# A change to a kernel

A Trainium2 kernel in raw Bass. Each change is traced through the code before it is run; then its result is given, and at the end why.

## The inputs

From the reference program:

~~~python
D_MODEL = 1024
BATCH = 1
SEQ = 512
DEPTH = 2
MIX_WIDTH = D_MODEL
GM_GROUPS = 4
GM_DIM = MIX_WIDTH // 2 // GM_GROUPS
GM_W = GM_GROUPS * GM_DIM
GM_CHUNK = 128
ML_HEADS = 4
ML_DIM = MIX_WIDTH // 2 // ML_HEADS
ML_W = ML_HEADS * ML_DIM
ML_CHUNK = 128
CONV_WIDTH = 4
EV_IN = 2 * GM_W + 4 * ML_W + 2 * ML_HEADS
MLA_HEADS = 8
QK_NOPE = 128
QK_ROPE = 64
V_DIM = 128
Q_LORA = 512
KV_LORA = 256
ROPE_THETA = 10000.0
Q_BLOCK = 128
OD_IN = Q_LORA + KV_LORA + QK_ROPE
PEER_HEADS = 8
N_KEYS = 128
N_EXPERTS = N_KEYS * N_KEYS
PEER_TOPK = 16
PEER_QDIM = 256
PEER_HALF = PEER_QDIM // 2
PEER_BLOCK = 512
EPS = 1e-6
kernel_name = "hybrid_sgu_mlstm_mla_peer_trunk"
_drawn_inputs = setup_inputs
def setup_inputs(seed: int = 0) -> dict:
    key = jax.random.key(seed)
    ks = jax.random.split(key, 28)
    ne = (DEPTH + 1) // 2
    no = DEPTH // 2
    nrm = lambda k, shape, scale: jax.random.normal(k, shape, jnp.float32) * scale
    gain = lambda k, shape: 1.0 + 0.01 * jax.random.normal(k, shape, jnp.float32)
    return {
        "x": jax.random.normal(ks[0], (BATCH, SEQ, D_MODEL), jnp.float32),
        "norm_mix": gain(ks[1], (DEPTH, D_MODEL)),
        "norm_ffn": gain(ks[2], (DEPTH, D_MODEL)),
        "norm_final": gain(ks[3], (D_MODEL,)),
        "ev_w_in": nrm(ks[4], (ne, D_MODEL, EV_IN), D_MODEL ** -0.5),
        "ev_gm_v_gain": gain(ks[5], (ne, GM_W)),
        "ev_gm_ws": nrm(ks[6], (ne, GM_GROUPS, GM_CHUNK, GM_CHUNK), GM_CHUNK ** -0.5),
        "ev_gm_b": gain(ks[7], (ne, GM_GROUPS, GM_CHUNK)),
        "ev_conv_w": nrm(ks[8], (ne, CONV_WIDTH, 2 * ML_W), CONV_WIDTH ** -0.5),
        "ev_conv_b": nrm(ks[9], (ne, 2 * ML_W), 0.01),
        "ev_i_bias": nrm(ks[10], (ne, ML_HEADS), 0.01),
        "ev_f_bias": 3.0 + 0.5 * jax.random.normal(ks[11], (ne, ML_HEADS), jnp.float32),
        "ev_h_gain": gain(ks[12], (ne, ML_W)),
        "ev_w_out": nrm(ks[13], (ne, MIX_WIDTH, D_MODEL), MIX_WIDTH ** -0.5),
        "od_w_in": nrm(ks[14], (no, D_MODEL, OD_IN), D_MODEL ** -0.5),
        "od_q_gain": gain(ks[15], (no, Q_LORA)),
        "od_kv_gain": gain(ks[16], (no, KV_LORA)),
        "od_w_uq": nrm(ks[17], (no, Q_LORA, MLA_HEADS * (QK_NOPE + QK_ROPE)), Q_LORA ** -0.5),
        "od_w_ukv": nrm(ks[18], (no, KV_LORA, MLA_HEADS * (QK_NOPE + V_DIM)), KV_LORA ** -0.5),
        "od_w_out": nrm(ks[19], (no, MLA_HEADS * V_DIM, D_MODEL), (MLA_HEADS * V_DIM) ** -0.5),
        "peer_w_q": nrm(ks[20], (DEPTH, D_MODEL, PEER_HEADS * PEER_QDIM), D_MODEL ** -0.5),
        "peer_keys": nrm(ks[21], (DEPTH, PEER_HEADS, 2, N_KEYS, PEER_HALF), PEER_HALF ** -0.5),
        "peer_u": nrm(ks[22], (DEPTH, N_EXPERTS, D_MODEL), D_MODEL ** -0.5),
        "peer_v": nrm(ks[23], (DEPTH, N_EXPERTS, D_MODEL), (PEER_HEADS * PEER_TOPK) ** -0.5),
    }
def setup_inputs(seed=0):
    import zlib
    import numpy as np
    out = dict(_drawn_inputs(seed))
    spreads = {}
    factors = {'norm_mix': 5.636,
     'norm_ffn': 64.0,
     'norm_final': 35.824,
     'ev_gm_v_gain': 27.556,
     'ev_gm_b': 21.531,
     'ev_conv_b': 64.0,
     'ev_i_bias': 64.0,
     'ev_h_gain': 64.0,
     'od_q_gain': 27.772,
     'od_kv_gain': 30.058}
    for name, (base, spread) in spreads.items():
        noise = np.random.default_rng([zlib.crc32(name.encode()), seed]).standard_normal(out[name].shape)
        drawn = base * np.exp(spread * noise) if base else spread * noise
        out[name] = __import__('jax').numpy.asarray(drawn.astype(out[name].dtype))
    for name, factor in factors.items():
        out[name] = (out[name] * factor).astype(out[name].dtype)
    return out
~~~

## The kernel

This version passes the check below. Parts that the changes do not touch are left out, as marked.

~~~python
from contextlib import ExitStack
import concourse.bass as bass
from concourse import mybir
import numpy as np
F32 = mybir.dt.float32
F32R = mybir.dt.float32r
BF16 = mybir.dt.bfloat16
U32 = mybir.dt.uint32
I32 = mybir.dt.int32
ALU = mybir.AluOpType
ACT = mybir.ActivationFunctionType
AX = mybir.AxisListType
P = 128
D = 1024
KT = D // P
T = 512
TT = T // P
EPS = 1e-6
G_N, G_D = 4, 128
H_E, D_E = 4, 128
MIX = G_N * G_D
CONV = 4
H_A, NOPE, ROPE, V_D = 8, 128, 64, 128
Q_LORA, KV_LORA = 512, 256
A_SCALE = float(np.float32((NOPE + ROPE) ** -0.5))
# ... lines 26 to 33 stand in the diff
class Chain:
    def __init__(self, eng, sem, base=0):
        self.eng, self.sem, self.base, self.n = eng, sem, base, 0
    def mark(self, ins):
        self.n += 1
        ins.then_inc(self.sem, 1)
    def then(self, ins):
        self.mark(ins)
        self.eng.wait_ge(self.sem, self.base + self.n)
    def then_pass(self, ins, passed):
        self.then(ins)
        self.eng.sem_inc(passed, 1)
# ... lines 46 to 51 left out
class Stage:
# ... lines 53 to 59 left out
    def sb(self, name, shape, dt=F32):
        return self.ctx.enter_context(self.nc.sbuf_tensor(f"{self.name}_{name}", shape, dt))
    def sb_split(self, name, shape):
        at = (self.nc.sbuf_base + 31) // 32 * 32
# ... lines 64 to 66 left out
    def sem(self, name):
        s = self.nc.alloc_semaphore(f"{self.name}_{name}")
        SEMAPHORES.append(s)
        return s
# ... lines 71 to 80 left out
def constants(nc, K, ins):
    with Stage(nc, "const") as st:
        loaded, made = st.sem("loaded"), st.sem("made")
        with nc.Block() as block:
            @block.sync
            def _(sp):
                sp.dma_start(K["X"][:], ins["x"].rearrange("a (c p) d -> p (a c) d", p=P)).then_inc(loaded, 16)
                sp.wait_ge(loaded, 16)
            @block.gpsimd
            def _(pool):
# ... lines 91 to 94 left out
                pool.iota(K["iota_i"][:], [[1, KEYS]], base=0, channel_multiplier=0).then_inc(made, 1)
                pool.wait_ge(made, 1)
                pool.tensor_copy(K["iota"][:], K["iota_i"][:])
                pool.affine_select(out=K["ident"][:], in_=K["ident"][:], compare_op=ALU.not_equal, fill=1.0,
                                   base=0, pattern=[[-1, P]], channel_multiplier=1)
                pool.affine_select(out=K["sel"][:], in_=K["sel"][:], compare_op=ALU.not_equal, fill=1.0,
                                   base=0, pattern=[[-1, H_E], [0, P]], channel_multiplier=1).then_inc(made, 1)
                pool.wait_ge(made, 2)
def norm_transpose(nc, K, name, gain, xT=None, split=None, ahead=None):
    X, ident = K["X"], K["ident"]
    HALF = TT // 2
    with Stage(nc, name) as st:
# ... lines 107 to 115 left out
        with nc.Block() as block:
# ... lines 117 to 122 left out
            def _(act):
                for c in range(HALF):
                    act.activation(sq[:, c], X[:, c], ACT.Square, accum_out=ss[:, c:c + 1]).then_inc(squared, 1)
# ... lines 126 to 129 left out
                for c in range(HALF, TT):
                    act.activation(xs[:, c], X[:, c], ACT.Copy, scale=y[:, c:c + 1]).then_inc(scaled_act, 1)
# ... lines 132 to 138 left out
            def _(dve):
# ... lines 140 to 145 left out
                for c in range(HALF):
                    dve.tensor_scalar(xs[:, c], X[:, c], y[:, c:c + 1], None, ALU.mult).then_inc(scaled, 1)
# ... lines 148 to 164 left out
def final_norm(nc, K, gain, out):
    X = K["X"]
    with Stage(nc, "fin") as st:
# ... lines 168 to 172 left out
        with nc.Block() as block:
            @block.scalar
            def _(act):
                for c in range(TT):
                    if c >= 2:
                        act.wait_ge(squared, c - 1)
                    act.activation(sq[:, c % 2], X[:, c], ACT.Square, accum_out=ss[:, c:c + 1]).then_inc(squared, 1)
# ... lines 180 to 196 left out
            def _(sp):
                sp.dma_start(grow[:], gain.to_broadcast([P, D])).then_inc(gain_in, 16)
# ... lines 199 to 202 left out
class OutputWeights:
    def __init__(self, nc, st, name, src, top):
        self.src = src
# ... lines 206 to 212 left out
    def load(self, sp):
        half = KT // 2
        for n in range(2):
            ks = slice(n * half, (n + 1) * half)
            sp.dma_start(self.raw[:, ks], self.src[:, ks]).then_inc(self.loaded[n], 16)
# ... lines 218 to 220 left out
    def take_rest(self, pool, k):
        pool.wait_ge(self.copied, k + 1)
        high, rest = self.split
        pool.tensor_tensor(rest[:, k], self.raw[:, k], as_f32(high[:, k]), ALU.subtract)
def project_out(nc, K, name, w, cat=None, split=None):
    X, ident = K["X"], K["ident"]
    wh, wl = w
    turn = cat is not None
    with Stage(nc, name) as st:
# ... lines 230 to 232 left out
        with nc.Block() as block:
# ... lines 234 to 255 left out
            def _(dve):
                if turn:
                    for k in range(KT):
                        dve.wait_ge(c_high, k + 1)
                        dve.tensor_tensor(cl[:, k], bank[k][:], as_f32(ch[:, k]), ALU.subtract).then_inc(c_rest, 1)
                for b in range(BLOCKS):
                    xb = X[:, b // 2, b % 2 * 512:(b % 2 + 1) * 512]
                    dve.wait_ge(made, b + 1)
                    dve.tensor_tensor(xb, xb, bank[b][:], ALU.add)
def load_head(sp, buf, ins, h):
    sp.dma_start(buf["wq"][:, h % 2], ins["wq"][h]).then_inc(buf["w_in"][h % 2], 16)
    sp.dma_start(buf["keys"][:, h % 2], ins["keys"][h]).then_inc(buf["k_in"][h % 2], 16)
def peer_retrieve(nc, K, name, buf, ins, x, pair_i, pair_j, pair_g, limit):
# ... lines 269 to 275 stand in the diff
        S = st.sb("S", [P, 2, M, KEYS])
        S2 = st.sb("S2", [P, M, KEYS])
        top = st.sb("top", [P, M, TOPK])
        top_u = st.sb("top_u", [P, M, TOPK], U32)
        top_n = st.sb("top_n", [P, 2, M, TOPK])
        cand = st.sb("cand", [P, TT, CAND])
        cand2 = st.sb("cand2", [P, TT, CAND])
        code = st.sb("code", [P, 2, TT, CAND])
# ... lines 284 to 293 stand in the diff
        num = st.sb("num", [P, TT, H_P])
        ci = st.sb("ci", [P, TT, PAIRS], I32)
        cj = st.sb("cj", [P, TT, PAIRS], I32)
        assert nc.sbuf_base <= limit, "the pair tables would be overwritten"
        bank = st.banks(8)
# ... lines 299 to 329 stand in the diff
                        sp.wait_ge(q_made, i * 2 + (u - 1))
                        sp.dma_start(wq[:, u], ins["wq"][bass.ds(h, 1)].rearrange("a p k q -> p (a k) q")).then_inc(w_in[u], 16)
                        sp.wait_ge(s_made, i * 2 + (u - 1))
# ... lines 333 to 366 stand in the diff
                number(0, H_P - 2)
                part(0, H_P - 2)
                choose(1, H_P - 3)
                number(1, H_P - 1)
                choose(0, H_P - 2)
# ... lines 372 to 383 stand in the diff
                    last.then_inc(q_made, 1)
                def scores(u, h):
                    pe.wait_ge(k_in[u], h * 8 + (16 - 8 * u))
                    pe.wait_ge(q_out, h + 1)
                    pe.wait_ge(s_free, h + 1)
                    for s in range(2):
                        for c in range(TT):
# ... lines 391 to 397 stand in the diff
                for n, src in enumerate((K["tab_i"], K["tab_j"], K["tab_g"])):
                    pe.wait_ge(ready, n + 1)
                    for c in range(TT):
                        last = pe.transpose(bank[n][:, c * P:(c + 1) * P], src[:, c], ident[:])
                    last.then_inc(turned, 1)
            @block.scalar
            def _(act):
                act.sem_inc(q_free, 2)
                act.sem_inc(s_free, 2)
                def query(u, h):
                    act.wait_ge(q_made, h + 1)
                    act.activation(qT[:, u, 0], bank[2 * u][:], ACT.Copy)
                    act.activation(qT[:, u, 1], bank[2 * u + 1][:], ACT.Copy).then_inc(q_out, 1)
                    act.wait_ge(q_out, h + 1)
                    act.sem_inc(q_free, 1)
                def scores(u, h):
                    act.wait_ge(s_made, h + 1)
                    act.wait_ge(ranked, h + 1)
                    act.activation(S[:, u, 0:TT], bank[4 + 2 * u][:].rearrange("p (c n) -> p c n", c=TT), ACT.Copy)
                    act.activation(S[:, u, TT:M], bank[5 + 2 * u][:].rearrange("p (c n) -> p c n", c=TT),
                                   ACT.Copy).then_inc(s_out, 1)
                    act.wait_ge(s_out, h + 1)
                    act.sem_inc(s_free, 1)
                def mark(u, h):
                    act.wait_ge(parted, h + 1)
                    act.activation(apart[:, u], apart[:, u], ACT.Abs).then_inc(absed, 1)
                    act.wait_ge(absed, h + 1)
                    act.activation(apart[:, u], apart[:, u], ACT.Relu, scale=-1.0, bias=K["one"][:, 0:1]).then_inc(marked, 1)
                def copy_high(u, h):
                    act.wait_ge(w_in[u], h * 8 + (16 - 8 * u))
                    for half in range(2):
                        ks = slice(half * KT // 2, (half + 1) * KT // 2)
                        act.activation(wq_high[:, u, ks], wq[:, u, ks], ACT.Copy).then_inc(w_high, 1)
# ... lines 431 to 440 left out
                with act.Fori(1, H_P // 2 - 1) as i:
                    for u in range(2):
                        head(u, i * 2 + u)
                head(0, H_P - 2)
                head(1, H_P - 1)
                mark(0, H_P - 2)
                act.wait_ge(expd, 1)
                act.activation(big[:], big[:], ACT.Exp).then_inc(expd, 1)
                for n, dst in enumerate((pair_i, pair_j, pair_g)):
                    act.wait_ge(turned, n + 1)
                    act.activation(dst[:], bank[n][:], ACT.Copy).then_inc(spread, 1)
            @block.vector
# ... lines 453 to 461 stand in the diff
                    dve.sem_inc(passed, 1)
                    for m in range(M):
                        last = dve.max(top[:, m, 0:8], S[:, u, m])
                    own.then_pass(last, passed)
                    for m in range(M):
                        dve.match_replace(S2[:, m], top[:, m, 0:8], S[:, u, m], NEG)
                        last = dve.max_index(top_u[:, m, 0:8], top[:, m, 0:8], S[:, u, m])
                    own.then_pass(last, passed)
                    for m in range(M):
                        last = dve.max(top[:, m, 8:16], S2[:, m])
                    own.then_pass(last, passed)
                    for m in range(M):
# ... lines 474 to 486 stand in the diff
                    for c in range(TT):
                        dve.match_replace(cand2[:, c], best[:, c, 0:8], cand[:, c], NEG)
                        last = dve.max_index(at_u[:, c, 0:8], best[:, c, 0:8], cand[:, c])
                    own.then_pass(last, passed)
                    for c in range(TT):
                        last = dve.max(best[:, c, 8:16], cand2[:, c])
                    own.then_pass(last, passed)
                    for c in range(TT):
                        last = dve.max_index(at_u[:, c, 8:16], best[:, c, 8:16], cand2[:, c])
                    own.then(last)
                    if not isinstance(h, int) or h >= 2:
                        dve.wait_ge(parted, h - 1)
                    dve.tensor_copy(at[:, u], at_u[:]).then_inc(located, 1)
                    own.then(dve.tensor_copy(val[:, :, bass.ds(h, 1)].rearrange("p c a k -> p c (a k)"), best[:]))
# ... lines 501 to 525 stand in the diff
                own.then(dve.tensor_copy(K["tab_i"][:], cj[:]))
                dve.sem_inc(ready, 1)
                own.then(dve.scalar_tensor_tensor(out=K["tab_j"][:], in0=K["tab_i"][:], scalar=-float(KEYS), in1=codf,
                                                  op0=ALU.mult, op1=ALU.add))
                dve.sem_inc(ready, 1)
                dve.wait_ge(expd, 2)
                own.then(dve.tensor_reduce(num[:], big[:], AX.X, ALU.add))
                own.then(dve.reciprocal(num[:], num[:]))
                own.then(dve.tensor_tensor(K["tab_g"][:].rearrange("p c (h k) -> p c h k", h=H_P), big[:],
                                           num[:].unsqueeze(3).to_broadcast([P, TT, H_P, TOPK]), ALU.mult))
                dve.sem_inc(ready, 1)
def peer_mix(nc, K, name, u_dram, v_dram, g_dram, xh, xl, arena, pair_i, pair_j, pair_g):
    X = K["X"]
# ... lines 539 to 541 left out
    iota = K["iota"]
    KB = 1024
    with Stage(nc, name) as st:
        st.sb("arena", [P, 152 * KB // 4])
        def at(n, shape, kb, dt=F32):
# ... lines 547 to 575 left out
        with nc.Block() as block:
            @block.sync
            def _(sp):
                def rows(t, g, c):
                    return t[bass.ds(g * GROUP + 2 * c, 2)].rearrange("j p n -> p j n")
                for c in range(TT):
                    if c == TT - 1:
                        sp.wait_ge(stored[0], 32)
                        for n in range(2):
                            sp.dma_start(u_raw[:, 2 * n:2 * n + 2], rows(u_dram, 0, n)).then_inc(u_in[n], 16)
                        for n in range(2):
                            sp.dma_start(v_raw[:, 2 * n:2 * n + 2], rows(v_dram, 0, n)).then_inc(v_in[n], 16)
# ... lines 588 to 592 left out
                for c in range(2):
                    sp.wait_ge(u_rest, 2 * c + 2)
                    sp.dma_start(u_raw[:, 2 * c:2 * c + 2], rows(u_dram, 1, c)).then_inc(u_in[c], 16)
                def step(g, par):
                    vg, ug, gg = (sp.snap(g * GROUP + k * GROUP) if not isinstance(g, int) else g * GROUP + k * GROUP for k in (1, 3, 2))
                    for c in range(2):
                        if has(g, 1) and has(g, 0):
                            src = v_dram[bass.ds(vg + 2 * c, 2)].rearrange("j p n -> p j n")
                            sp.wait_ge(v_rest, g * GROUP + (2 * c + 2))
                            sp.dma_start(v_raw[:, 2 * c:2 * c + 2], src).then_inc(v_in[c], 16)
                        if has(g, 3):
                            src = u_dram[bass.ds(ug + 2 * c, 2)].rearrange("j p n -> p j n")
                            sp.wait_ge(u_rest, g * GROUP + (2 * GROUP + 2 * c + 2))
                            sp.dma_start(u_raw[:, 2 * c:2 * c + 2], src).then_inc(u_in[c], 16)
                    if has(g, 2) and has(g, 0):
                        src = g_dram[bass.ds(gg, GROUP)].rearrange("j p n -> p j n")
                        sp.wait_ge(weighed, g * GROUP + GROUP)
                        sp.dma_start(gate[:, par], src).then_inc(g_in[par], 16)
                steps(sp, step)
            @block.gpsimd
            def _(pool):
                for c in range(TT):
                    with pool.Fori(0, HALVES) as i:
                        for u in range(2):
                            t0 = i * (2 * BT) + (c * P + u * BT)
                            pool.wait_ge(hot, i * 4 + (2 * (c * NB + u) + 1))
                            pool.tensor_tensor(hot_j[:, u], hot_j[:, u],
                                               pair_g[:, bass.ds(t0, BT)].unsqueeze(2).to_broadcast([P, BT, KEYS]), ALU.mult).then_inc(gated, 1)
# ... lines 621 to 663 left out
            def _(dve):
                for c in range(TT):
                    with dve.Fori(0, HALVES) as i:
                        for u in range(2):
                            t0 = i * (2 * BT) + (c * P + u * BT)
                            dve.wait_ge(spread, i * 2 + (c * NB + u + 1))
                            dve.tensor_tensor(hot_j[:, u], iota[:].unsqueeze(1).to_broadcast([P, BT, KEYS]),
                                              pair_j[:, bass.ds(t0, BT)].unsqueeze(2).to_broadcast([P, BT, KEYS]), ALU.is_equal).then_inc(hot, 1)
                            dve.tensor_tensor(hot_i[:, u], iota[:].unsqueeze(1).to_broadcast([P, BT, KEYS]),
                                              pair_i[:, bass.ds(t0, BT)].unsqueeze(2).to_broadcast([P, BT, KEYS]), ALU.is_equal).then_inc(hot, 1)
                for s in range(GROUP):
                    dve.wait_ge(u_high, s + 1)
                    dve.tensor_tensor(ul[:, s], u_raw[:, s], uh[:, s].bitcast(F32), ALU.subtract).then_inc(u_rest, 1)
                def step(g, par):
                    for s in range(GROUP):
                        e = g * GROUP + s
                        if has(g, 0):
                            dve.wait_ge(v_high, e + 1)
                            dve.tensor_tensor(vl[:, s], v_raw[:, s], vh[:, s].bitcast(F32), ALU.subtract).then_inc(v_rest, 1)
# ... lines 683 to 690 left out
                        if has(g, 2):
                            dve.wait_ge(u_high, e + (2 * GROUP + 1))
                            dve.tensor_tensor(ul[:, s], u_raw[:, s], uh[:, s].bitcast(F32), ALU.subtract).then_inc(u_rest, 1)
                        if has(g, 1):
                            dve.wait_ge(a_high, e + (GROUP + 1))
                            dve.tensor_tensor(al[:, 1 - par, s], act_raw[:, s], ah[:, 1 - par, s].bitcast(F32),
                                              ALU.subtract).then_inc(a_rest, 1)
                    if has(g, 0):
                        for b in range(BLOCKS):
                            xb = X[:, b // 2, (b % 2) * 512:(b % 2 + 1) * 512]
                            dve.wait_ge(made, g * BLOCKS + (b + 1))
                            dve.tensor_tensor(xb, xb, bank[b % 4][:], ALU.add).then_inc(added, 1)
                steps(dve, step)
            @block.tensor
            def _(pe):
# ... lines 706 to 717 left out
                def step(g, par):
                    if has(g, 1):
                        for s in range(GROUP):
# ... lines 721 to 724 left out
                            for k in range(KT):
                                hi, lo = uh[:, s, k * P:(k + 1) * P], ul[:, s, k * P:(k + 1) * P]
# ... lines 727 to 730 left out
                    if has(g, 0):
                        pe.wait_ge(a_rest, g * GROUP + GROUP)
                        pe.wait_ge(v_rest, g * GROUP + GROUP)
                        for b in range(BLOCKS):
# ... lines 735 to 737 left out
                            for s in range(GROUP):
                                hi, lo = ah[:, par, s, tok], al[:, par, s, tok]
# ... lines 740 to 744 left out
def peer(nc, K, layer, ins, g_dram):
    name = f"peer{layer}"
    with Stage(nc, name) as st:
        xh, xl = st.sb("xh", [P, KT, T], F32R), st.sb("xl", [P, KT, T], F32R)
        arena = (nc.sbuf_base + 31) // 32 * 32
        pair_i, pair_j, pair_g = (
            nc.alloc_sbuf_tensor_at(f"{name}_{n}", [P, T], F32, offset=arena + (144 + 2 * i) * 1024)
            for i, n in enumerate(("pair_i", "pair_j", "pair_g")))
        with Stage(nc, name + "x") as sx:
            for n in ("tab_i", "tab_j", "tab_g"):
                K[n] = sx.sb(n, [P, TT, PAIRS])
# ... lines 756 to 762 stand in the diff
            norm_transpose(nc, K, name + "n", ins["norm_ffn_c"][layer], split=(xh, xl), ahead=first_heads)
            peer_retrieve(nc, K, name + "r", buf, own, (xh, xl), pair_i, pair_j, pair_g,
                          limit=arena + 144 * 1024)
        peer_mix(nc, K, name + "e", ins["peer_u_l"][layer], ins["peer_v_l"][layer], g_dram, xh, xl,
                 arena, pair_i, pair_j, pair_g)
def even_mixer(nc, K, ins):
    with Stage(nc, "ev") as st:
        top = nc.sbuf_usable_end // 32 * 32 - TT * 2 * MIX * 4
        cat = nc.alloc_sbuf_tensor_at("ev_cat", [P, TT, 2 * MIX], F32, offset=top)
        w_out = OutputWeights(nc, st, "ev", ins["ev_w_out_l"], top)
        with Stage(nc, "evi") as si:
            B = {
# ... lines 775 to 794 left out
def even_project(nc, K, ins, x, W, B):
    QK = 2 * H_E
# ... lines 797 to 799 left out
    with Stage(nc, "evp") as st:
# ... lines 801 to 808 left out
        w_high, w_rest, g_high, g_rest = (st.sem(n) for n in ("w_high", "w_rest", "g_high", "g_rest"))
        step, silued, fed, expd, logged = (st.sem(n) for n in ("step", "silued", "fed", "expd", "logged"))
        first_item = [0, 4] + [QK + 1 + n * TT for n in range(4)]
        with nc.Block() as block:
# ... lines 813 to 823 left out
            def _(pe):
                for n in range(ITEMS):
# ... lines 826 to 832 left out
                    for k in range(KT):
                        flags = (k == 0, k == KT - 1)
                        xk = (x[0][:, k], x[1][:, k])
                        if n in first_item:
                            pe.wait_ge(w_rest, KT * first_item.index(n) + k + 1)
# ... lines 838 to 848 left out
            def block_free(eng, b):
                if b >= 2:
                    eng.wait_ge(made, first_item[b - 1])
            @block.vector
            def _(dve):
                own = Chain(dve, step)
                qk = B["qk"]
                def rest(b):
                    for k in range(KT):
                        dve.wait_ge(w_high, KT * b + k + 1)
                        dve.tensor_tensor(wl[:, b % 2, k], raw[:, k], wh[:, b % 2, k].bitcast(F32), ALU.subtract).then_inc(w_rest, 1)
# ... lines 860 to 873 left out
                dve.tensor_tensor(gl[:], wg[:], as_f32(gh[:]), ALU.subtract).then_inc(g_rest, 1)
# ... lines 875 to 882 left out
                dve.tensor_scalar(lin[:, 0], gate[FQ:FQ + H_E, :], bias[FQ:FQ + H_E, 0:1], None, ALU.add).then_inc(by_dve, 1)
# ... lines 884 to 898 left out
            def _(act):
                def high(b):
                    act.wait_ge(w_in, 16 * (b + 1))
                    block_free(act, b)
                    for k in range(KT):
                        act.activation(wh[:, b % 2, k], raw[:, k], ACT.Copy).then_inc(w_high, 1)
# ... lines 905 to 913 left out
                for n in range(4 * TT):
                    b, c = n // TT, n % TT
                    act.wait_ge(made, QK + 1 + n + 1)
                    src = bank[(QK + 1 + n) % 8]
                    if b < 2:
                        done = act.activation(B["uv"[b]][:, c], src[:], ACT.Gelu_apprx_tanh)
                    elif b == 2:
                        done = act.activation(B["v1"][:, c, :, 0:D_E], src[:].rearrange("p (h d) -> p h d", h=H_E), ACT.Copy)
                    else:
                        done = act.activation(B["og"][:, c], src[:], ACT.Sigmoid)
                    done.then_inc(by_act, 1)
# ... lines 925 to 930 left out
def even_gating(nc, K, ins, B, cat, ahead):
    N = TT * G_N
    with Stage(nc, "evg") as st:
        ws = st.sb("ws", [P, G_N, P])
        sb = st.sb("sb", [P, G_N])
# ... lines 936 to 940 left out
        with nc.Block() as block:
            @block.sync
            def _(sp):
                sp.dma_start(ws[:], ins["ev_gm_ws_l"]).then_inc(ws_in, 16)
                sp.dma_start(sb[:], ins["ev_gm_b_l"]).then_inc(rest_in, 16)
                sp.dma_start(gain[:], ins["ev_gm_v_gain"].to_broadcast([P, MIX])).then_inc(rest_in, 16)
                ahead(sp)
            @block.gpsimd
            def _(pool):
                pool.wait_ge(ws_in, 16)
                pool.affine_select(out=ws[:], in_=ws[:], compare_op=ALU.is_ge, fill=0.0, base=0,
                                   pattern=[[0, G_N], [1, P]], channel_multiplier=-1).then_inc(masked, 1)
# ... lines 953 to 989 left out
        last = dve.tensor_scalar(ss[:, cols], ss[:, cols], 1.0 / w, EPS, ALU.mult, ALU.add)
# ... lines 991 to 995 left out
def mlstm_gates(nc, K, B, wT, col, dec, w_out):
    with Stage(nc, "evm") as st:
        ones = st.sb("ones", [H_E, P])
        b = st.sb("b", [H_E, TT, P])
        M = st.sb("M", [H_E, TT, P])
# ... lines 1001 to 1072 left out
def mlstm_cells(nc, K, ins, B, wT, col, dec, cat, w_out):
    W = D_E + 1
    N = TT * H_E
# ... lines 1076 to 1196 left out
def mla_mixer(nc, K, ins):
    LAT, KB = Q_LORA + KV_LORA, 1024
    QK_, VK = Q_LORA // P, KV_LORA // P
    with Stage(nc, "od") as st:
# ... lines 1201 to 1214 left out
        with Stage(nc, "odx") as sx:
# ... lines 1216 to 1218 left out
            def loads(sp):
                sp.dma_start(wr[:], ins["od_w_kr_l"]).then_inc(wr_in, 16)
                for n in range(2):
                    ks = slice(n * KT // 2, (n + 1) * KT // 2)
# ... lines 1223 to 1237 left out
def rotate(dve, own, out, rows, cos, sin, tmp):
    H = ROPE // 2
# ... lines 1240 to 1244 left out
def mla_latents(nc, K, ins, x, weights, key_weights, c, cos, sin, kr, lat_in, wr_in, tab_in, limit):
# ... lines 1246 to 1250 left out
    with Stage(nc, "odl") as st:
# ... lines 1252 to 1259 left out
        gain_in, made, w_high, w_rest, keyed = (st.sem(n) for n in ("gain_in", "made", "w_high", "w_rest", "keyed"))
# ... lines 1261 to 1340 left out
def mla_heads(nc, K, W, rest, heads_in, c, cos, sin, qT, qr, kT, v, limit):
    QK_, VK = Q_LORA // P, KV_LORA // P
    R = H_A * ROPE // P
    with Stage(nc, "odh") as st:
        H = {n: st.sb(f"high_{n}", [P, QK_ if n in "qr" else VK, H_A * ROPE if n == "r" else H_A * P], F32R) for n in "qrkv"}
# ... lines 1346 to 1348 left out
        w_high, w_rest, made, by_act, by_dve, step = (st.sem(n) for n in ("w_high", "w_rest", "made", "by_act", "by_dve", "step"))
        tiles = [(n, k) for n in "qrkv" for k in range(H[n].shape[1])]
        order = [("q", h) for h in range(H_A)] + [("r", r) for r in range(R)] + [("k", h) for h in range(H_A)] + [("v", n) for n in range(BLOCKS)]
# ... lines 1352 to 1354 left out
        with nc.Block() as block:
            @block.tensor
            def _(pe):
                def product(n, k):
                    kind, i = order[n]
                    ks = H[kind].shape[1]
                    kc = k if kind in "qr" else QK_ + k
                    if kind == "v":
                        tok, half = slice(i // 2 * P, (i // 2 + 1) * P), slice(i % 2 * 512, (i % 2 + 1) * 512)
# ... lines 1364 to 1374 left out
                for n in range(H_A, len(order)):
                    kind, i = order[n]
                    pe.wait_ge(*readers[n - 8])
                    if i == 0:
                        pe.wait_ge(w_rest, tiles.index((kind, H[kind].shape[1] - 1)) + 1)
# ... lines 1380 to 1382 left out
            def _(act):
                act.wait_ge(heads_in, 64)
                for n, k in tiles:
                    act.activation(H[n][:, k], W[n][:, k], ACT.Copy).then_inc(w_high, 1)
                for n, (kind, i) in enumerate(order):
# ... lines 1388 to 1390 left out
                    dst = {"q": qT[:, i], "k": kT[:, i], "v": v[:, i // 2, i % 2 * 512:(i % 2 + 1) * 512]}[kind]
                    act.activation(dst, bank[n % 8][:], ACT.Copy).then_inc(by_act, 1)
            @block.vector
            def _(dve):
                own = Chain(dve, step)
                for m, (n, k) in enumerate(tiles):
                    dve.wait_ge(w_high, m + 1)
                    dve.tensor_tensor(rest[n][:, k], W[n][:, k], as_f32(H[n][:, k]), ALU.subtract).then_inc(w_rest, 1)
# ... lines 1399 to 1403 left out
def mla_attend(nc, K, qT, qr, kT, kr, v, o, w_out):
    N = H_A * TT
    AHEAD = 4
    TURN = AHEAD - 1
    with Stage(nc, "oda") as st:
# ... lines 1409 to 1411 left out
        top, sums, inv = st.sb("top", [P, N]), st.sb("sums", [P, N]), st.sb("inv", [P, N])
# ... lines 1413 to 1420 left out
        with nc.Block() as block:
# ... lines 1422 to 1425 left out
            def _(pool):
                pool.memset(mask[:], 0.0).then_inc(zeroed, 1)
                pool.wait_ge(zeroed, 1)
                pool.affine_select(out=mask[:], in_=mask[:], compare_op=ALU.is_ge, fill=NEG, base=0,
                                   pattern=[[-1, P]], channel_multiplier=1).then_inc(masked, 1)
# ... lines 1431 to 1433 left out
            def _(pe):
                def score(n):
# ... lines 1436 to 1438 left out
                    keys, half = (c + 1) * P, h % 2 * ROPE
# ... lines 1440 to 1467 left out
            def _(dve):
                dve.wait_ge(masked, 1)
                def top_of(n):
# ... lines 1471 to 1473 left out
                    dve.tensor_tensor(diag, diag, mask[:], ALU.add).then_inc(hidden, 1)
                    dve.wait_ge(hidden, n + 1)
                    dve.tensor_reduce(top[:, n:n + 1], bank[n % 3][:, 0:(c + 1) * P], AX.X, ALU.max).then_inc(reduced, 1)
                    dve.wait_ge(reduced, n + 1)
                    dve.tensor_scalar(top[:, n:n + 1], top[:, n:n + 1], -A_SCALE, None, ALU.mult).then_inc(maxed, 1)
                def norm(n):
                    h, c = items[n]
                    dve.wait_ge(expd, n + 1)
                    dve.reciprocal(inv[:, n:n + 1], sums[:, n:n + 1]).then_inc(inverted, 1)
# ... lines 1483 to 1485 left out
                def store_rest(h):
                    dve.wait_ge(stored_high, h + 1)
                    dve.tensor_tensor(ol[:, h], bank[6 + h % 2][:], as_f32(oh[:, h]), ALU.subtract).then_inc(stored, 1)
# ... lines 1489 to 1496 left out
            def _(act):
                def exp_of(n):
# ... lines 1499 to 1502 left out
                    act.activation(prob[:, n % AHEAD, 0:(c + 1) * P], bank[n % 3][:, 0:(c + 1) * P], ACT.Exp, scale=A_SCALE,
                                   bias=top[:, n:n + 1], accum_out=sums[:, n:n + 1]).then_inc(expd, 1)
# ... lines 1505 to 1522 left out
def lay_out(a):
    a = {k: np.asarray(v) for k, v in a.items()}
    def rows(w):
        *lead, kp, n = w.shape
        return np.ascontiguousarray(np.moveaxis(w.reshape(*lead, kp // P, P, n), -3, -2))
    def cols(g):
        *lead, kp = g.shape
        return np.ascontiguousarray(np.swapaxes(g.reshape(*lead, kp // P, P), -1, -2))
    L = 2
    out = {"x": a["x"]}
    out["norm_mix_c"], out["norm_ffn_c"] = cols(a["norm_mix"]), cols(a["norm_ffn"])
    out["norm_final_r"] = a["norm_final"][None, :]
    w = rows(a["peer_w_q"])
    out["peer_wq_l"] = np.ascontiguousarray(np.moveaxis(w.reshape(L, P, KT, H_P, QD), 3, 1))
    out["peer_keys_l"] = np.ascontiguousarray(np.transpose(a["peer_keys"], (0, 1, 4, 2, 3)))
# ... lines 1538 to 1543 stand in the diff
    gates = np.zeros((P, KT, P), np.float32)
    gates[:, :, 0:H_E] = w[:, :, 6 * MIX:6 * MIX + H_E]
    gates[:, :, 32:32 + H_E] = w[:, :, 6 * MIX + H_E:6 * MIX + 2 * H_E]
    out["ev_w_gates_l"] = gates
    out["ev_bias_l"] = np.ascontiguousarray(np.stack([a["ev_i_bias"][0], a["ev_f_bias"][0]])[:, :, None])
    out["ev_conv_w_l"] = np.ascontiguousarray(np.transpose(a["ev_conv_w"][0].reshape(CONV, 2 * H_E, P), (2, 1, 0)))
    out["ev_conv_b_l"] = cols(a["ev_conv_b"][0])
    out["ev_gm_ws_l"] = np.ascontiguousarray(np.transpose(a["ev_gm_ws"][0], (2, 0, 1)))
    out["ev_gm_b_l"] = np.ascontiguousarray(a["ev_gm_b"][0].T)
    out["ev_gm_v_gain"], out["ev_h_gain"] = a["ev_gm_v_gain"], a["ev_h_gain"]
    out["ev_w_out_l"] = rows(a["ev_w_out"][0])
# ... lines 1555 to 1567 left out
    half = ROPE // 2
# ... lines 1569 to 1574 left out
def program(nc, ins, out, stages="all"):
    SEMAPHORES.clear()
    with ExitStack() as ctx:
        def sb(name, shape, dt=F32):
            return ctx.enter_context(nc.sbuf_tensor(name, shape, dt))
        K = {"X": sb("X", [P, TT, D]), "ident": sb("ident", [P, P]), "iota": sb("iota", [P, KEYS]),
             "iota_i": sb("iota_i", [P, KEYS], I32), "sel": sb("sel", [H_E, H_E, P]),
             "eps": sb("eps", [P, 1]), "one": sb("one", [P, 1])}
        g_dram = nc.dram_tensor("gates", (KEYS, P, T), F32).ap()
# ... lines 1584 to 1596 left out
def kernel(**inputs):
# ... lines 1598 to 1601 left out
    ins = {n[3:]: nc.dram_tensor(n, v.shape, F32, kind="ExternalInput").ap() for n, v in arrays.items()}
# ... lines 1603 to 1605 left out
~~~

## The check

Each version is built for the chip and then run in the instruction-level simulator with its race detector on. The run must end, and the outputs must be finite and agree with the reference within bounds. A version can fail by a data race, a semaphore race, a deadlock, NaN or inf, wrong values, a read of memory that it has not written, or a refusal by the build. The simulator fills memory that was never written with NaN and refuses most reads of bytes that still belong to an earlier tile.

## Change 1, to the kernel above

~~~diff
--- before.py
+++ after.py
@@ -26,8 +26,22 @@
 H_P, KEYS, TOPK, QD = 8, 128, 16, 256
 PAIRS = H_P * TOPK
 NEG = -3.0e38
-STAIRS = [(0, 1, 16), (1, 1, 8), (2, 1, 5), (3, 1, 4), (4, 1, 3), (5, 3, 2), (8, 8, 1)]
-CAND = sum(n * w for _, n, w in STAIRS)
+def runs(lo, hi):
+    out = []
+    for a in range(TOPK):
+        if hi(a) > lo(a):
+            if out and out[-1][2:] == (lo(a), hi(a) - lo(a)):
+                out[-1] = (out[-1][0], out[-1][1] + 1) + out[-1][2:]
+            else:
+                out.append((a, 1, lo(a), hi(a) - lo(a)))
+    return out
+STAIRS = runs(lambda a: 0, lambda a: TOPK // (a + 1))
+EARLY = TOPK // 2
+NEAR = runs(lambda a: 0, lambda a: EARLY // (a + 1))
+FAR = runs(lambda a: EARLY // (a + 1), lambda a: TOPK // (a + 1))
+CAND, CAND_NEAR = (sum(rows * w for _, rows, _, w in part) for part in (STAIRS, NEAR))
+PICKS = ((0, EARLY, CAND_NEAR, 0), (EARLY, TOPK - EARLY, CAND, EARLY * CAND_NEAR))
+PICK_WIDTH = sum(n * w for _, n, w, _ in PICKS)
 GROUP = 4
 N_GROUPS = KEYS // GROUP
 BLOCKS = TT * 2
@@ -269,7 +283,6 @@
     ident = K["ident"]
     M = 2 * TT
     wq, keys, w_in, k_in = buf["wq"], buf["keys"], buf["w_in"], buf["k_in"]
-    BIG = [P, TT, TOPK, CAND]
     with Stage(nc, name) as st:
         wq_high, wq_rest = st.sb("wq_high", [P, 2, KT, QD], F32R), buf["wq_rest"]
         qT = st.sb("qT", [P, 2, 2, T])
@@ -284,10 +297,9 @@
         best = st.sb("best", [P, TT, TOPK])
         at_u = st.sb("at_u", [P, TT, TOPK], U32)
         at = st.sb("at", [P, 2, TT, TOPK])
-        apart = st.sb("apart", [P, 2, TT, TOPK, CAND], BF16)
-        picked = st.sb("picked", [P, 2, TT, TOPK, CAND])
+        apart = st.sb("apart", [P, 2, TT, PICK_WIDTH], BF16)
+        picked = st.sb("picked", [P, 2, TT, PICK_WIDTH])
         place = st.sb("place", [P, CAND])
-        place_i = st.sb("place_i", [P, CAND], I32)
         val = st.sb("val", [P, TT, H_P, TOPK])
         cod = st.sb("cod", [P, TT, H_P, TOPK])
         big = st.sb("big", [P, TT, H_P, TOPK])
@@ -299,31 +311,44 @@
         q_made, q_out, s_made, s_out = (st.sem(n) for n in ("q_made", "q_out", "s_made", "s_out"))
         q_free, s_free, ranked = (st.sem(n) for n in ("q_free", "s_free", "ranked"))
         step, passed, placed, expd, ready, turned, spread = (st.sem(n) for n in ("step", "passed", "placed", "expd", "ready", "turned", "spread"))
-        w_high, rest_dve, rest_pool = (st.sem(n) for n in ("w_high", "rest_dve", "rest_pool"))
+        w_high, rest_first, rest_second = (st.sem(n) for n in ("w_high", "rest_first", "rest_second"))
         numbered, located, coded, parted, absed, marked, chosen = (
             st.sem(n) for n in ("numbered", "located", "coded", "parted", "absed", "marked", "chosen"))
-        def wide_place():
-            return place[:].unsqueeze(1).unsqueeze(1).to_broadcast(BIG)
-        def wide_at(u):
-            return at[:, u].unsqueeze(3).to_broadcast(BIG)
-        def wide_code(u):
-            return code[:, u].unsqueeze(2).to_broadcast(BIG)
-        def stairs(eng, dst, src):
+        def part_of(buffer, u, pick):
+            _, n, w, o = pick
+            return buffer[:, u, :, o:o + n * w].rearrange("p c (k n) -> p c k n", k=n)
+        def wide_place(pick):
+            _, n, w, _ = pick
+            return place[:, 0:w].unsqueeze(1).unsqueeze(1).to_broadcast([P, TT, n, w])
+        def wide_at(u, pick):
+            k, n, w, _ = pick
+            return at[:, u, :, k:k + n].unsqueeze(3).to_broadcast([P, TT, n, w])
+        def wide_code(u, pick):
+            _, n, w, _ = pick
+            return code[:, u, :, 0:w].unsqueeze(2).to_broadcast([P, TT, n, w])
+        def sum_picked(dve, u, h):
+            for pick in PICKS:
+                k, n = pick[:2]
+                last = dve.tensor_reduce(cod[:, :, bass.ds(h, 1), k:k + n].rearrange("p c a k -> p c (a k)"),
+                                         part_of(picked, u, pick), AX.X, ALU.add)
+            return last
+        def sums(eng, dst, src, stairs):
             o = 0
-            for a, rows, w in STAIRS:
+            for a, rows, b, w in stairs:
                 last = eng.tensor_tensor(
                     dst[:, :, o:o + rows * w].rearrange("p c (a b) -> p c a b", a=rows),
                     src[:, 0:TT, a:a + rows].unsqueeze(3).to_broadcast([P, TT, rows, w]),
-                    src[:, TT:M, 0:w].unsqueeze(2).to_broadcast([P, TT, rows, w]), ALU.add)
+                    src[:, TT:M, b:b + w].unsqueeze(2).to_broadcast([P, TT, rows, w]), ALU.add)
                 o += rows * w
             return last
-        def take_rest(eng, u, h, half, done):
-            ks = slice(half * KT // 2, (half + 1) * KT // 2)
-            eng.wait_ge(w_high, h * 2 + (1 + half))
+        def take_rest(eng, u, h, first, last, done):
+            ks = slice(first * KT // 2, (last + 1) * KT // 2)
+            eng.wait_ge(w_high, h * 2 + (1 + last))
             eng.tensor_tensor(wq_rest[:, u, ks], wq[:, u, ks], as_f32(wq_high[:, u, ks]), ALU.subtract).then_inc(done, 1)
         with nc.Block() as block:
             @block.sync
             def _(sp):
+                sp.dma_start(place[:], ins["place"].to_broadcast([P, CAND])).then_inc(placed, 16)
                 with sp.Fori(1, H_P // 2) as i:
                     for u in range(2):
                         h = sp.snap(i * 2 + u)
@@ -333,34 +358,35 @@
                         sp.dma_start(keys[:, u], ins["keys"][bass.ds(h, 1)].rearrange("a p s n -> p (a s) n")).then_inc(k_in[u], 16)
             @block.gpsimd
             def _(pool):
-                pool.iota(place_i[:], [[1, CAND]], base=0, channel_multiplier=0).then_inc(placed, 1)
-                pool.wait_ge(placed, 1)
-                pool.tensor_copy(place[:], place_i[:]).then_inc(placed, 1)
-                pool.wait_ge(placed, 2)
+                pool.wait_ge(placed, 16)
                 def number(u, h):
                     pool.wait_ge(numbered, h + 1)
                     if not isinstance(h, int) or h >= 2:
                         pool.wait_ge(chosen, h - 1)
-                    stairs(pool, code[:, u], top_n[:, u]).then_inc(coded, 1)
+                    sums(pool, code[:, u], top_n[:, u], NEAR + FAR).then_inc(coded, 1)
                 def part(u, h):
                     pool.wait_ge(located, h + 1)
-                    pool.tensor_tensor(apart[:, u], wide_place(), wide_at(u), ALU.subtract).then_inc(parted, 1)
+                    for pick in PICKS:
+                        last = pool.tensor_tensor(part_of(apart, u, pick), wide_place(pick), wide_at(u, pick), ALU.subtract)
+                    last.then_inc(parted, 1)
                 def choose(u, h):
                     pool.wait_ge(marked, h + 1)
                     pool.wait_ge(coded, h + 1)
-                    pool.tensor_tensor(picked[:, u], apart[:, u], wide_code(u), ALU.mult).then_inc(chosen, 1)
-                take_rest(pool, 0, 0, 1, rest_pool)
-                take_rest(pool, 1, 1, 1, rest_pool)
-                take_rest(pool, 0, 2, 1, rest_pool)
+                    for pick in PICKS:
+                        last = pool.tensor_tensor(part_of(picked, u, pick), part_of(apart, u, pick), wide_code(u, pick), ALU.mult)
+                    last.then_inc(chosen, 1)
+                take_rest(pool, 0, 0, 1, 1, rest_second)
+                take_rest(pool, 1, 1, 1, 1, rest_second)
+                take_rest(pool, 0, 2, 0, 1, rest_second)
                 number(0, 0)
                 part(0, 0)
-                take_rest(pool, 1, 3, 1, rest_pool)
+                take_rest(pool, 1, 3, 0, 1, rest_second)
                 number(1, 1)
                 part(1, 1)
                 choose(0, 0)
                 with pool.Fori(1, H_P // 2 - 1) as i:
                     for u in range(2):
-                        take_rest(pool, u, i * 2 + (u + 2), 1, rest_pool)
+                        take_rest(pool, u, i * 2 + (u + 2), 0, 1, rest_second)
                         number(u, i * 2 + u)
                         part(u, i * 2 + u)
                         choose(1 - u, i * 2 + (u - 1))
@@ -372,12 +398,15 @@
             @block.tensor
             def _(pe):
                 def query(u, h):
-                    pe.wait_ge(rest_dve, h + 1)
+                    if isinstance(h, int):
+                        pe.wait_ge(rest_first, h + 1)
+                    else:
+                        pe.wait_ge(rest_second, h + 1)
                     pe.wait_ge(q_free, h + 1)
                     for s in range(2):
                         for k in range(KT):
-                            if s == 0 and k == KT // 2:
-                                pe.wait_ge(rest_pool, h + 1)
+                            if isinstance(h, int) and s == 0 and k == KT // 2:
+                                pe.wait_ge(rest_second, h + 1)
                             w = (slice(None), u, k, slice(s * P, (s + 1) * P))
                             last = split_product(pe, bank[2 * u + s][:], (wq_high[w], wq_rest[w]), (x[0][:, k], x[1][:, k]),
                                                  k == 0, k == KT - 1)
@@ -391,7 +420,10 @@
                             last = pe.matmul(bank[4 + 2 * u + s][:, c * P:(c + 1) * P],
                                              qT[:, u, s, c * P:(c + 1) * P], keys[:, u, s], start=True, stop=True)
                     last.then_inc(s_made, 1)
-                with pe.Fori(0, H_P // 2) as i:
+                for h in range(2):
+                    query(h, h)
+                    scores(h, h)
+                with pe.Fori(1, H_P // 2) as i:
                     for u in range(2):
                         query(u, i * 2 + u)
                         scores(u, i * 2 + u)
@@ -453,9 +485,9 @@
             def _(dve):
                 STEPS = 10
                 dve.sem_inc(ranked, 2)
-                take_rest(dve, 0, 0, 0, rest_dve)
-                take_rest(dve, 1, 1, 0, rest_dve)
-                dve.wait_ge(placed, 2)
+                take_rest(dve, 0, 0, 0, 0, rest_first)
+                take_rest(dve, 1, 1, 0, 0, rest_first)
+                dve.wait_ge(placed, 16)
                 def rank(u, h):
                     own = Chain(dve, step, h * STEPS)
                     dve.wait_ge(s_out, h + 1)
@@ -474,13 +506,11 @@
                         last = dve.max_index(top_u[:, m, 8:16], top[:, m, 8:16], S2[:, m])
                     own.then(last)
                     dve.sem_inc(ranked, 1)
-                    if not isinstance(h, int) or h + 2 < H_P:
-                        take_rest(dve, u, h + 2, 0, rest_dve)
                     if not isinstance(h, int) or h >= 2:
                         dve.wait_ge(coded, h - 1)
                     dve.tensor_scalar(top_n[:, u, 0:TT], top_u[:, 0:TT], float(KEYS), None, ALU.mult)
                     dve.tensor_copy(top_n[:, u, TT:M], top_u[:, TT:M]).then_inc(numbered, 1)
-                    own.then_pass(stairs(dve, cand, top), passed)
+                    own.then_pass(sums(dve, cand, top, STAIRS), passed)
                     for c in range(TT):
                         last = dve.max(best[:, c, 0:8], cand[:, c])
                     own.then_pass(last, passed)
@@ -501,25 +531,26 @@
                     assert own.n == STEPS, own.n
                 def gather(u, h):
                     dve.wait_ge(chosen, h + 1)
-                    dve.tensor_reduce(cod[:, :, bass.ds(h, 1)].rearrange("p c a k -> p c (a k)"), picked[:, u], AX.X, ALU.add)
+                    sum_picked(dve, u, h)
                 rank(0, 0)
                 rank(1, 1)
-                with dve.Fori(0, H_P // 2 - 2) as i:
+                with dve.Fori(0, H_P // 2 - 1) as i:
                     for u in range(2):
                         rank(u, i * 2 + (u + 2))
                         gather(u, i * 2 + u)
-                for h in range(H_P - 2, H_P):
-                    rank(h % 2, h)
-                    gather(h % 2, h - 2)
                 own = Chain(dve, step, H_P * STEPS)
                 own.then(dve.tensor_tensor(big[:], val[:], val[:, :, :, 0:1].to_broadcast([P, TT, H_P, TOPK]), ALU.subtract))
                 dve.sem_inc(expd, 1)
-                own.then(dve.tensor_tensor(picked[:, 1], wide_place(), wide_at(1), ALU.is_equal))
+                for pick in PICKS:
+                    last = dve.tensor_tensor(part_of(picked, 1, pick), wide_place(pick), wide_at(1, pick), ALU.is_equal)
+                own.then(last)
                 dve.wait_ge(coded, H_P)
-                own.then(dve.tensor_tensor(picked[:, 1], picked[:, 1], wide_code(1), ALU.mult))
-                dve.tensor_reduce(cod[:, :, H_P - 1], picked[:, 1], AX.X, ALU.add)
+                for pick in PICKS:
+                    last = dve.tensor_tensor(part_of(picked, 1, pick), part_of(picked, 1, pick), wide_code(1, pick), ALU.mult)
+                own.then(last)
+                sum_picked(dve, 1, H_P - 1)
                 dve.wait_ge(chosen, H_P - 1)
-                own.then(dve.tensor_reduce(cod[:, :, H_P - 2], picked[:, 0], AX.X, ALU.add))
+                own.then(sum_picked(dve, 0, H_P - 2))
                 codf = cod[:].rearrange("p c h k -> p c (h k)")
                 own.then(dve.tensor_copy(ci[:], codf))
                 own.then(dve.tensor_scalar(cj[:], ci[:], 7, None, ALU.arith_shift_right))
@@ -756,7 +787,7 @@
             wq, wq_rest = sx.sb_split("wq", [P, 2, KT, QD])
             buf = {"wq": wq, "wq_rest": wq_rest, "keys": sx.sb("keys", [P, 2, 2, KEYS]),
                    "w_in": [sx.sem(f"w_in{b}") for b in range(2)], "k_in": [sx.sem(f"k_in{b}") for b in range(2)]}
-            own = {"wq": ins["peer_wq_l"][layer], "keys": ins["peer_keys_l"][layer]}
+            own = {"wq": ins["peer_wq_l"][layer], "keys": ins["peer_keys_l"][layer], "place": ins["place"]}
             def first_heads(sp):
                 for h in range(2):
                     load_head(sp, buf, own, h)
@@ -1538,6 +1569,10 @@
     u = a["peer_u"].reshape(L, KEYS, KEYS, KT, P)
     out["peer_u_l"] = np.ascontiguousarray(np.transpose(u, (0, 2, 4, 3, 1))).reshape(L, KEYS, P, D)
     out["peer_v_l"] = np.ascontiguousarray(np.swapaxes(a["peer_v"].reshape(L, KEYS, KEYS, D), 1, 2))
+    def pairs(stairs):
+        return [(r, c) for a, n, b, w in stairs for r in range(a, a + n) for c in range(b, b + w)]
+    order = pairs(STAIRS)
+    out["place"] = np.array([[order.index(p) for p in pairs(NEAR + FAR)]], np.float32)
     w = rows(a["ev_w_in"][0])
     order = [2 * MIX, 3 * MIX, 0, MIX, 4 * MIX, 5 * MIX]
     out["ev_w_in_l"] = np.ascontiguousarray(np.stack([w[:, :, o:o + MIX] for o in order]))
~~~

### Trace

**Step 1. The hunks in order.**
- Constants: `runs` builds `STAIRS`, `NEAR` and `FAR` as (a, rows, b, w). New are `EARLY`, `CAND_NEAR`, `PICKS` and `PICK_WIDTH`.
- `BIG` goes. `apart` and `picked` shrink to `[P, 2, TT, PICK_WIDTH]`. `place_i` goes.
- Semaphores `rest_dve`/`rest_pool` become `rest_first`/`rest_second`. The `wide_*` helpers take a pick. `sums` replaces `stairs`, and `take_rest` takes a range of halves.
- sync: a DMA fills `place` and raises `placed` by 16.
- gpsimd: iota and copy go. `number` uses NEAR + FAR, `part` and `choose` issue two instructions, and heads 2 to 7 take both halves of the rest.
- tensor: `query` has static and dynamic forms. Heads 0 and 1 are peeled.
- vector: `take_rest` leaves `rank`, the head loop makes three trips, and gather and the tail go by picks.
- `own` gains `"place"`, and `lay_out` gains the `place` array.

**Step 2. The tables.** `TOPK // (a + 1)` is 16, 8, 5, 4, 3, 2, 2, 2, then 1 eight times. `STAIRS` is (0,1,0,16), (1,1,0,8), (2,1,0,5), (3,1,0,4), (4,1,0,3), (5,3,0,2), (8,8,0,1), so `CAND` is 50 as before. `EARLY` is 8. `NEAR` is (0,1,0,8), (1,1,0,4), (2,2,0,2), (4,4,0,1): 20. `FAR` is (0,1,8,8), (1,1,4,4), (2,1,2,3), (3,1,2,2), (4,1,1,2), (5,3,1,1), (8,8,0,1): 30. Together they make 50. `runs` would join rows across a gap, but no row is skipped before a later one. `PICKS` is (0, 8, 20, 0), (8, 8, 50, 160), and the width is 160 + 400 = 560. The two spans tile 0 to 560, so `apart[:, u]`, which ACT reads whole in `mark`, is fully written by `part`.

**Step 3. Can one of the first eight ranks lie outside NEAR?** Rank k < 8 at (a, b) has (a+1)(b+1) - 1 pairs that are at least as large, so strict order gives (a+1)(b+1) ≤ 8, which is NEAR. With equal sums, the dominating pairs have smaller a, or the same a and smaller b. They come earlier in the `STAIRS` order of `cand`, so a first-index choice takes them first. The restriction loses nothing.

**Step 4. Do indices and codes use one order?** `cand` is built by `sums(dve, cand, top, STAIRS)`, so `at` counts in STAIRS order. `code` is in NEAR + FAR order, and `place` holds `order.index(p) for p in pairs(NEAR + FAR)`, the STAIRS index for each code column. `pairs` walks rows, then columns, as the rearrange `(a b)` does. Every pair of NEAR and FAR is in STAIRS. `order` is consumed before it is rebound, and the comprehension's `a` and `w` stay local. The differences are integers up to 49 in magnitude, exact in bf16, and one column per rank becomes 1. The values agree.

**Step 5. Operand shapes.** `src[:, TT:M, b:b + w]` reaches 8+8 = 16, inside TOPK. `part_of` gives `[P, 4, 8, 20]` and `[P, 4, 8, 50]`; the three broadcasts have the same shapes, with three free dims each. The reduce gives `[P, 4, 8]`. Does `cod[:, :, bass.ds(h, 1), k:k + n].rearrange("p c a k -> p c (a k)")` fail to merge, since a steps 16 and k covers 8? The dim a has size 1. The printed load `ins["keys"][bass.ds(h, 1)].rearrange("a p s n -> p (a s) n")` merges a size-1 dim whose step does not match either, and it builds. `bass.ds` with an integer h is already used for `val` in `rank(0, 0)`. PSUM is touched by no new operand, and GpSimd stays in SBUF.

**Step 6. Who writes `place`?** `sp.dma_start(place[:], ins["place"].to_broadcast([P, CAND])).then_inc(placed, 16)` stands first on SP. The source is (1, 50), broadcast like `gain.to_broadcast([P, D])`. Pool and DVE each wait for `placed` ≥ 16. The Trainium skill's page on DMA says only the full 16 means that all data landed, and no other DMA shares the semaphore, so both readers are covered. `ins` is built from every array of `arrays`, whose making is left out; `place` comes from `lay_out` like the others.

**Step 7. The rest of the weights.** Head 0: DVE takes k 0 to 3 after `w_high` ≥ 1, and Pool k 4 to 7 after `w_high` ≥ 2. PE waits `rest_first` ≥ 1, then `rest_second` ≥ 1 at k = 4. Head 1 has 2 and 2. Head 2: Pool runs `take_rest(pool, 0, 2, 0, 1, ...)` after `w_high` ≥ 6, covers k 0 to 7 and brings `rest_second` to 3; PE's dynamic query waits for 3. The Pool loop at i = 1 takes heads 4 and 5, at i = 2 heads 6 and 7, ending at 8, which query 7 needs. One engine raises each semaphore.
Could the SP reload of `wq` overtake a read? It waits `q_made` ≥ h - 1, which follows PE's wait on `rest_second`, which follows Pool's read. Could Pool overwrite `wq_rest` too early? Its `w_high` comes after `w_in`, which follows `q_made` for the slot's previous head.

**Step 8. Deadlock.** Pool's waits on `w_high` have the same numbers in the same places: 2, 4, 6, 8, then 10 to 16. PE loses its `rest_dve` wait after head 1, and DVE loses waits. The ACT `head` lines are left out but unchanged. Query 2 needs only Pool work that precedes `number(0, 0)`, and that Pool wait needs only `q_made` ≥ 1 and ACT's copy. No new edge closes a cycle. PE peeled heads 0, 1 plus trips 1 to 3 cover all eight.

**Step 9. Lost orderings.** PE formerly learned through `rest_dve` that `rank` had advanced. Does anything rely on that? Banks are guarded by `q_free` and `s_free`, `S` by `ranked`, and key loads by `s_made`; `qT` is rewritten after `q_made`, which follows the earlier scores on PE. Nothing remains open.

**Step 10. The three-trip DVE loop.** Trips i = 0, 1, 2 give rank 2, gather 0, rank 3, gather 1, and so on to rank 7, gather 5: the old sequence. `take_rest` was the only branch that needed a static end. Chain marks stay at ten, since `take_rest` never marked.

**Step 11. Reuse of `picked`.** `choose(u, h + 2)` writes what `gather(u, h)` reads. Pool first passes `number(1 - u, h + 3)`, which waits for `numbered` ≥ h + 4, raised in the rank that follows that gather on DVE. The skill's PSUM page calls the VectorE queue strict FIFO. At the end, `choose(0, 6)` follows `number(1, 7)`, after gather 4. `gather` 5 precedes the DVE tail's rewrite of `picked[:, 1]`, with the waited `big` subtraction between them. Both is_equal instructions are finished by `own.then(last)` before the mult, and both mults before the reduces. `cod` is read after a wait on the last reduce in that queue.

**Step 12. Double instructions on Pool.** `part` and `choose` increment on their second instruction only. Each core keeps its own order on its own partitions, and the instruction completes when all eight are done, so the count covers the first as well.

**Step 13. Space and weighing.** `apart` and `picked` shrink and `place_i` goes, so `limit` is safer. No fault was found. The riskiest new access is PE's read of both halves of `wq_rest` for heads 2 to 7, closed by `pe.wait_ge(rest_second, h + 1)`. The residual risk is a builder rule on the partial-row merge of `cod`. The forecast is a pass.

Verdict before the run: it passes the check (chance of passing: 90 in 100).

### Result

The version passed the check.

## Why change 1 passed

A near version failed with a semaphore race:

~~~text
SemaphoreRace: Pool (I-2403) increments semaphore 192:peer0r_rest_first from 2 to 3 and is not ordered after PE (I-2638)'s wait for it >= 2, which can be met by DVE (I-2865) (incremented it to 2) and also by this update: on hardware the wait may pass after either.
~~~

From that version to this one:

~~~diff
--- before.py
+++ after.py
@@ -342,7 +342,7 @@
                 o += rows * w
             return last
-        def take_rest(eng, u, h, half, done):
-            ks = slice(half * KT // 2, (half + 1) * KT // 2)
-            eng.wait_ge(w_high, h * 2 + (1 + half))
+        def take_rest(eng, u, h, first, last, done):
+            ks = slice(first * KT // 2, (last + 1) * KT // 2)
+            eng.wait_ge(w_high, h * 2 + (1 + last))
             eng.tensor_tensor(wq_rest[:, u, ks], wq[:, u, ks], as_f32(wq_high[:, u, ks]), ALU.subtract).then_inc(done, 1)
         with nc.Block() as block:
@@ -376,12 +376,10 @@
                         last = pool.tensor_tensor(part_of(picked, u, pick), part_of(apart, u, pick), wide_code(u, pick), ALU.mult)
                     last.then_inc(chosen, 1)
-                take_rest(pool, 0, 0, 1, rest_second)
-                take_rest(pool, 1, 1, 1, rest_second)
-                take_rest(pool, 0, 2, 0, rest_first)
-                take_rest(pool, 0, 2, 1, rest_second)
+                take_rest(pool, 0, 0, 1, 1, rest_second)
+                take_rest(pool, 1, 1, 1, 1, rest_second)
+                take_rest(pool, 0, 2, 0, 1, rest_second)
                 number(0, 0)
                 part(0, 0)
-                take_rest(pool, 1, 3, 0, rest_first)
-                take_rest(pool, 1, 3, 1, rest_second)
+                take_rest(pool, 1, 3, 0, 1, rest_second)
                 number(1, 1)
                 part(1, 1)
@@ -389,6 +387,5 @@
                 with pool.Fori(1, H_P // 2 - 1) as i:
                     for u in range(2):
-                        take_rest(pool, u, i * 2 + (u + 2), 0, rest_first)
-                        take_rest(pool, u, i * 2 + (u + 2), 1, rest_second)
+                        take_rest(pool, u, i * 2 + (u + 2), 0, 1, rest_second)
                         number(u, i * 2 + u)
                         part(u, i * 2 + u)
@@ -402,9 +399,12 @@
             def _(pe):
                 def query(u, h):
-                    pe.wait_ge(rest_first, h + 1)
+                    if isinstance(h, int):
+                        pe.wait_ge(rest_first, h + 1)
+                    else:
+                        pe.wait_ge(rest_second, h + 1)
                     pe.wait_ge(q_free, h + 1)
                     for s in range(2):
                         for k in range(KT):
-                            if s == 0 and k == KT // 2:
+                            if isinstance(h, int) and s == 0 and k == KT // 2:
                                 pe.wait_ge(rest_second, h + 1)
                             w = (slice(None), u, k, slice(s * P, (s + 1) * P))
@@ -421,5 +421,8 @@
                                              qT[:, u, s, c * P:(c + 1) * P], keys[:, u, s], start=True, stop=True)
                     last.then_inc(s_made, 1)
-                with pe.Fori(0, H_P // 2) as i:
+                for h in range(2):
+                    query(h, h)
+                    scores(h, h)
+                with pe.Fori(1, H_P // 2) as i:
                     for u in range(2):
                         query(u, i * 2 + u)
@@ -483,6 +486,6 @@
                 STEPS = 10
                 dve.sem_inc(ranked, 2)
-                take_rest(dve, 0, 0, 0, rest_first)
-                take_rest(dve, 1, 1, 0, rest_first)
+                take_rest(dve, 0, 0, 0, 0, rest_first)
+                take_rest(dve, 1, 1, 0, 0, rest_first)
                 dve.wait_ge(placed, 16)
                 def rank(u, h):
~~~

The easiest thing to break was the hand-over of the weight rests, whose first half moves from DVE to Pool after head 1. In the passing code `rest_first` is raised by DVE alone, for heads 0 and 1, and `rest_second` by Pool alone. PE's query chooses by `if isinstance(h, int):`, and the peeled `for h in range(2):` makes exactly those two heads static. For the rests, dynamic heads wait only on `pe.wait_ge(rest_second, h + 1)`, after one Pool subtraction over both halves.

In the near version Pool also ran `take_rest(pool, 0, 2, 0, rest_first)`. The message has Pool taking `rest_first` from 2 to 3, unordered after PE's wait for 2 or more, which DVE should meet.

The printed lines show nothing that orders them; where ACT makes head 2's copy is left out. Pool's half waits for `w_high` of at least 5. For head 2 that copy needs the `wq` reload, which SP holds back only by `q_made` at 1, so the printed waits put it after query 0 and not after query 1's wait. If Pool came before DVE's second increment, PE could read head 1's first half of `wq_rest` too early (that schedule: not run).

The deciding rule comes from the message: a wait must not be reachable by a different increment that is ordered neither after the wait nor after the increments that it counts.

On a chip. No chip run of this version is shown, and a pass in the simulator leaves that open.

The trace in hindsight. The forecast was right. Step 7 decided it: "One engine raises each semaphore" is exactly what the near version lacked. It did not spell out that a shared `rest_first` would race.

Recounts agree: 20 + 30 = 50 pairs, 160 + 400 = 560 columns, `w_high` 6 for head 2, `rest_second` ending at 8, and gathers 0 to 5 in three trips.

Steps 7 and 8 rested partly on left-out ACT lines, step 6 on the left-out making of `arrays`, and step 3 on a first-index choice for equal sums. The pass settles step 13's doubt, that the builder accepts the partial-row merge of `cod`. It shows no wrong value on these inputs, but does not show that a tie occurred.

To carry over. When work that feeds a counted semaphore moves between engines partway through the heads, check that each wait's count can be reached by one engine's increments only, or that the other engine's next increment is ordered after that wait or after the increments that it counts.
